# A change to a kernel

A Trainium2 kernel in raw Bass. Each change is traced through the code before it is run; then its result is given, and at the end why.

## The inputs

From the reference program:

~~~python
D_MODEL = 2048
BATCH = 1
SEQ = 256
DEPTH = 1
N_Q_HEADS = 16
N_KV_HEADS = 4
HEAD_DIM = 64
WINDOW = 128
ATTN_BLOCK = 128
N_BUCKETS = 32
MAX_DISTANCE = 128
GLA_HEADS = 4
GLA_DK = D_MODEL // 2 // GLA_HEADS
GLA_DV = D_MODEL // GLA_HEADS
GLA_LOWRANK = 16
GLA_NORMALIZER = 16.0
GLA_CHUNK = 64
D_FF = 5632
CONV_WIDTH = 3
EPS = 1e-6
NEG_INF = -1e30
ATTN_Q_W = N_Q_HEADS * HEAD_DIM
ATTN_KV_W = N_KV_HEADS * HEAD_DIM
GLA_K_W = GLA_HEADS * GLA_DK
GLA_V_W = GLA_HEADS * GLA_DV
IN_SPLITS = (ATTN_Q_W, ATTN_KV_W, ATTN_KV_W, GLA_K_W, GLA_K_W, GLA_V_W, GLA_V_W, GLA_LOWRANK, D_MODEL, D_MODEL)
D_IN = sum(IN_SPLITS)
kernel_name = "hybrid_swa_sink_gla_convffn_adaln"
_drawn_inputs = setup_inputs
def setup_inputs(seed: int = 0) -> dict:
    key = jax.random.key(seed)
    ks = jax.random.split(key, 24)
    f32 = jnp.float32
    L, D = DEPTH, D_MODEL
    def nrm(k, shape, scale):
        return jax.random.normal(k, shape, f32) * scale
    return {
        "x": nrm(ks[0], (BATCH, SEQ, D), 1.0),
        "c": nrm(ks[1], (BATCH, D), 1.0),
        "rel_bias_table": nrm(ks[2], (N_BUCKETS, N_Q_HEADS), 0.5),
        "w_ada": nrm(ks[3], (L, D, 6 * D), D ** -0.5),
        "b_ada": nrm(ks[4], (L, 6 * D), 0.02),
        "norm1_gain": 1.0 + nrm(ks[5], (L, D), 0.02),
        "w_in": nrm(ks[6], (L, D, D_IN), D ** -0.5),
        "q_norm_gain": 1.0 + nrm(ks[7], (L, HEAD_DIM), 0.02),
        "k_norm_gain": 1.0 + nrm(ks[8], (L, HEAD_DIM), 0.02),
        "attn_sinks": nrm(ks[9], (L, N_Q_HEADS), 0.5),
        "w_gk_up": nrm(ks[10], (L, GLA_LOWRANK, GLA_K_W), GLA_LOWRANK ** -0.5),
        "b_gk": nrm(ks[11], (L, GLA_K_W), 0.02),
        "gla_norm_gain": 1.0 + nrm(ks[12], (L, GLA_DV), 0.02),
        "w_branch_attn": nrm(ks[13], (L, ATTN_Q_W, D), ATTN_Q_W ** -0.5),
        "w_branch_gla": nrm(ks[14], (L, GLA_V_W, D), GLA_V_W ** -0.5),
        "w_out": nrm(ks[15], (L, D, D), D ** -0.5),
        "norm2_gain": 1.0 + nrm(ks[16], (L, D), 0.02),
        "w_ffn_up": nrm(ks[17], (L, D, 2 * D_FF), D ** -0.5),
        "ffn_conv_w": nrm(ks[18], (L, CONV_WIDTH, 2 * D_FF), CONV_WIDTH ** -0.5),
        "ffn_conv_b": nrm(ks[19], (L, 2 * D_FF), 0.02),
        "w_ffn_down": nrm(ks[20], (L, D_FF, D), D_FF ** -0.5),
    }
def setup_inputs(seed=0):
    import zlib
    import numpy as np
    out = dict(_drawn_inputs(seed))
    spreads = {}
    factors = {'norm1_gain': 5.208,
     'q_norm_gain': 8.0,
     'k_norm_gain': 8.0,
     'attn_sinks': 200.0,
     'b_gk': 8.0,
     'gla_norm_gain': 8.0,
     'norm2_gain': 14.109,
     'ffn_conv_b': 16.573,
     'rel_bias_table': 5.2}
    for name, (base, spread) in spreads.items():
        noise = np.random.default_rng([zlib.crc32(name.encode()), seed]).standard_normal(out[name].shape)
        drawn = base * np.exp(spread * noise) if base else spread * noise
        out[name] = __import__('jax').numpy.asarray(drawn.astype(out[name].dtype))
    for name, factor in factors.items():
        out[name] = (out[name] * factor).astype(out[name].dtype)
    return out
~~~

## The kernel

This version passes the check below. Parts that the changes do not touch are left out, as marked.

~~~python
from contextlib import ExitStack
import numpy as np
import concourse.bass as bass
from concourse import mybir
F32 = mybir.dt.float32
F32R = mybir.dt.float32r
ALU = mybir.AluOpType
ACT = mybir.ActivationFunctionType
AX = mybir.AxisListType
ds = bass.ds
P = 128
D = 2048
T = 256
KT = D // P
NB = 512
NT = NB // P
HQ, HKV, DH = 16, 4, 64
NBUCKETS, MAXDIST = 32, 128
GH, DK, DV, LR, CH = 4, 256, 512, 16, 64
FF = 5632
FT = FF // P
# ... lines 22 to 25 left out
C_AQ, C_AKV, C_GQ, C_GV, C_GR, C_GLR = 0, 1024, 1536, 3584, 5632, 7680
C_GA, C_GB = 7696, 9744
SLOTS = 4
AHEAD = 4
# ... lines 30 to 37 stand in the diff
U_MERGE = 120
MERGE_UNITS = 8 + 8 + 4 + 8
U_WOUT = U_MERGE + 4 * MERGE_UNITS
U_UP = U_WOUT + 32
UP_STEPS = FF // NB
# ... lines 43 to 50 stand in the diff
    return (np.arange(NBUCKETS)[:, None] == bucket[None, :]).astype(np.float32)
class Run:
    def __init__(self, base, i=None, per=0):
        self.base, self.i, self.per = base, i, per
    def at(self, k=0):
        return self.base + k if self.i is None else self.i * self.per + (self.base + k)
    def slot(self, k):
        return (self.base + k) % SLOTS
    def landed(self, k):
        n = 16 * ((self.base + k) // SLOTS + 1)
        return n if self.i is None else self.i * (16 * self.per // SLOTS) + n
    def shifted(self, k):
        return Run(self.base + k, self.i, self.per)
class Own:
    def __init__(self, eng, sem):
        self.eng, self.sem, self.n, self.i, self.per = eng, sem, 0, None, 0
# ... lines 67 to 74 left out
        self.i, self.per, self.start = i, per, self.n
    def leave(self, turns):
        assert self.n - self.start == self.per, (self.n - self.start, self.per)
        self.n, self.i = self.start + turns * self.per, None
# ... lines 79 to 84 stand in the diff
    wo_u = wo[0].rearrange("(u k p) n -> u p k n", k=2, p=P)
    up_u = w_up[0].rearrange("(u k p) n -> u p k n", k=2, p=P)
    dn_u = w_dn[0].rearrange("(u k p) n -> u p k n", k=2, p=P)
    ada_k = w_ada[0].rearrange("(k p) n -> p k n", p=P)
# ... lines 89 to 91 left out
    def sb(name, at, shape, dt=F32):
        return nc.alloc_sbuf_tensor_at(name, shape, dt, offset=base + int(at * KB))
    h_hi = sb("h_hi", 0, [P, KT, T], F32R)
    h_lo = sb("h_lo", 16, [P, KT, T], F32R)
# ... lines 96 to 98 left out
    xT = sb("xT", 32, [P, KT, T])
    gv = sb("gv", 32, [P, GH, 2, DV])
    yg_lo = sb("yg_lo", 32, [P, KT, T], F32R)
# ... lines 102 to 107 stand in the diff
    gqk = sb("gqk", 80, [P, 2 * 8, T])
    m_hi = sb("m_hi", 80, [P, KT, T], F32R)
    vrows = sb("vrows", 96, [P, 5, P])
    lg = sb("lg", 96, [P, 8, T])
# ... lines 112 to 119 stand in the diff
    sq = sb("sq", 118, [P, NT, T])
    rstd = sb("rstd", 122, [P, NT, T])
    p1 = sb("p1", 118, [P, NT, 2 * P])
    p0 = sb("p0", 122, [P, NT, P])
    pt = sb("pt", 124, [P, 3, NB])
# ... lines 125 to 151 left out
    stage = sb("stage", 136, [P, SLOTS, 2, NB])
    w_hi = sb("w_hi", 152, [P, SLOTS, 2, NB], F32R)
    w_lo = sb("w_lo", 168, [P, SLOTS, 2, NB], F32R)
    ada = sb("ada", 184, [P, ADA_SLOTS, ADA_W])
    acc = sb("acc", 200, [P, ADA_W])
    acc_odd = sb("acc_odd", 99, [P, ADA_W])
# ... lines 158 to 163 left out
    vec = sb("vec", 205, [P, 5, P])
    def small(name, row, col, shape):
        return sb(name, 205 + (row * P + col) * 4 / KB, shape)
    a1, a2 = small("a1", 2, 88, [P, KT]), small("a2", 2, 104, [P, KT])
# ... lines 168 to 171 left out
    mod = small("mod", 4, 120, [P, 96])
# ... lines 173 to 176 left out
    ps = nc.alloc_psum_tensor("ps", [P, 2, NT, T], F32)
    b4 = nc.alloc_psum_tensor("b4", [P, NB], F32)
    b56 = nc.alloc_psum_tensor("b56", [P, NT, T], F32)
    b7 = nc.alloc_psum_tensor("b7", [P, NB], F32)
    ps_tok = ps[:].rearrange("p b j t -> p b (j t)").rearrange("p b (a n) -> p b a n", a=2)
    modp = b4[:, 0:ADA_COLS]
    hi_b4 = b4[:, T:2 * T]
    V_BADA = vec[:, 0, 0:96]
    V_G1 = vec[:, 0, 96:112]
# ... lines 186 to 191 left out
    with ExitStack() as ctx:
        def sem(name):
            return ctx.enter_context(nc.semaphore(name))
        stage_full = [sem(f"stage_full{i}") for i in range(SLOTS)]
        ada_full = [sem(f"ada_full{i}") for i in range(ADA_SLOTS)]
        hi_done = sem("hi_done")
        lo_done = sem("lo_done")
        used = sem("used")
        ps_free = [sem("ps_free0"), sem("ps_free1")]
        ada_done = sem("ada_done")
        mod_red = sem("mod_red")
        mod_ready = sem("mod_ready")
        acc_clear = sem("acc_clear")
        vec_in, x_in, misc_in = sem("vec_in"), sem("x_in"), sem("misc_in")
        consts, keep_ready = sem("consts"), sem("keep_ready")
        vec_tr, vec_ready = sem("vec_tr"), sem("vec_ready")
# ... lines 208 to 214 stand in the diff
        qk_sq, qk_sum, qk_rstd, k_ready, k_swapped = (
            sem("qk_sq"), sem("qk_sum"), sem("qk_rstd"), sem("k_ready"), sem("k_swapped"))
        scored, m_ready, exped, p_ready = sem("scored"), sem("m_ready"), sem("exped"), sem("p_ready")
# ... lines 218 to 234 left out
        act_own, dve_own, pool_own = sem("act_own"), sem("dve_own"), sem("pool_own")
        block = ctx.enter_context(nc.Block())
        @block.sync
        def _(sp):
            def load(u, k, src):
                if u.base + k >= SLOTS:
                    sp.wait_ge(lo_done, u.at(k - SLOTS + 1))
                sp.dma_start(stage[:, u.slot(k)], src).then_inc(stage_full[u.slot(k)], 16)
            def load_ada(a, k, kt, col):
                if a.base + k >= ADA_SLOTS:
                    sp.wait_ge(ada_done, a.at(k - ADA_SLOTS + 1))
                src = ada_k[:, kt, col] if isinstance(kt, int) else ada_k[:, ds(kt, 1), col].rearrange("p k n -> p (k n)")
                sp.dma_start(ada[:, a.slot(k)], src).then_inc(ada_full[a.slot(k)], 16)
            def store(b):
                sp.wait_ge(outs_ready, b + 1)
                sp.dma_start(out_t[:, :, b * NB:(b + 1) * NB], outs[:, b % 2]).then_inc(stored, 16)
            def rows(dram, n):
                return dram.rearrange("(r f) -> r f", f=n)
            sp.dma_start(vrows[0:96, 0, :], rows(b_ada[0], P)).then_inc(vec_in, 16)
            sp.dma_start(vrows[96:112, 0, :], rows(g1[0], P)).then_inc(vec_in, 16)
            sp.dma_start(vrows[112:128, 0, :], rows(c[0], P)).then_inc(vec_in, 16)
            sp.dma_start(x_tok[:], x[0].rearrange("(t p) n -> p t n", p=P)).then_inc(x_in, 16)
            sp.dma_start(vrows[0:88, 1, :], rows(conv_b[0], P)).then_inc(vec_in, 16)
            sp.dma_start(vrows[88:104, 1, :], rows(g2[0], P)).then_inc(vec_in, 16)
            sp.dma_start(vrows[104:112, 1, :], rows(bgk[0], P)).then_inc(vec_in, 16)
            sp.dma_start(vrows[112:116, 1, :], rows(ggla[0], P)).then_inc(vec_in, 16)
            for half in range(2):
                cols = slice(half * DH, (half + 1) * DH)
                sp.dma_start(vrows[116:117, 1, cols], qg).then_inc(vec_in, 16)
                sp.dma_start(vrows[117:118, 1, cols], kg).then_inc(vec_in, 16)
            for tap in range(3):
                sp.dma_start(vrows[0:88, 2 + tap, :], rows(conv_w[0, tap], P)).then_inc(vec_in, 16)
            sp.dma_start(relt[:], rel).then_inc(misc_in, 16)
            sp.dma_start(hot[:], onehot).then_inc(misc_in, 16)
            sp.dma_start(snkrow[:], sinks).then_inc(misc_in, 16)
# ... lines 270 to 289 stand in the diff
                        u = Run(unit0 + 8 * b, i, 16)
                        a = Run(KT * chunk + 4 * b, i, 8)
                        for k in range(8):
                            load(u, k, views[k][:, :, ds(i * (2 * NB) + (col0 + b * NB), NB)])
                            if k >= 4:
                                load_ada(a, k - 4, i * 8 + (4 * b + k - 4), slice(chunk * ADA_W, (chunk + 1) * ADA_W))
            two_by_two(U_GQK, w_in_u, C_GQ, 4)
            two_by_two(U_GV, w_in_u, C_GV, 5)
            two_by_two(U_GR, w_in_u, C_GR, 6)
            with sp.Fori(1, 5) as i:
                n0 = i * NB - NB
                a = Run(KT * 6, i, KT)
                kt = 0
                first = 0
# ... lines 304 to 312 left out
            sp.wait_ge(used, U_WOUT - 12)
            sp.dma_start(x1[:], xs).then_inc(x_back, 16)
# ... lines 315 to 320 left out
            for b in range(4):
                for k in range(DOWN_UNITS):
                    load(Run(U_DOWN + b * DOWN_UNITS), k, dn_u[k][:, :, b * NB:(b + 1) * NB])
# ... lines 324 to 326 left out
            sp.wait_ge(stored, 16 * 4)
        @block.gpsimd
        def _(pool):
# ... lines 330 to 332 left out
                                   pattern=[[-1, P]], channel_multiplier=1))
            own(pool.memset(ones[:], 1.0))
            own(pool.memset(halves[:], 0.0))
# ... lines 336 to 343 stand in the diff
            pool.affine_select(out=bias[:, :, 0:P], in_=bias[:, :, 0:P], compare_op=ALU.is_gt, fill=MASKED,
                               base=0, pattern=[[0, HQ], [1, P]], channel_multiplier=-1).then_inc(bias_ready, 1)
            pool.wait_ge(bias_ready, 2)
# ... lines 347 to 370 left out
        def _(act):
            own = Own(act, act_own)
            def hi(u, k):
                act.wait_ge(stage_full[u.slot(k)], u.landed(k))
                if u.base + k >= SLOTS:
                    act.wait_ge(used, u.at(k - SLOTS + 1))
                act.activation(w_hi[:, u.slot(k)], stage[:, u.slot(k)], ACT.Copy).then_inc(hi_done, 1)
            def rstd_of(dst, src, n):
                own(act.activation(dst, src, ACT.Ln, scale=1.0 / n, bias=eps[:, 0:1]))
                return act.activation(dst, dst, ACT.Exp, scale=-0.5)
            def results_out(b):
# ... lines 382 to 384 left out
                act.activation(outs[:, b % 2], b56[:].rearrange("p (a j) t -> p a (j t)", a=2), ACT.Copy).then_inc(outs_ready, 1)
            act.wait_ge(vec_ready, 1)
            act.activation(cact[:], V_C, ACT.Silu).then_inc(cact_ready, 1)
            for b in range(2):
                act.wait_ge(x_tr, 4 * (b + 1))
# ... lines 390 to 396 stand in the diff
            for k in range(4):
                hi(u, k)
            act.wait_ge(consts, 1)
            act.wait_ge(n1_sum, 1)
# ... lines 401 to 421 stand in the diff
                act.wait_ge(qk_sum, b + 1)
                rstd_of(rstd[:, 0:tiles], b56[:, 0:tiles], DH).then_inc(qk_rstd, 1)
            with act.Fori(0, 2) as i:
                for b in range(2):
                    u = Run(U_GQK + 8 * b, i, 16)
                    for k in range(AHEAD, 8 + AHEAD):
                        hi(u, k)
# ... lines 429 to 435 left out
            def probs_out(g):
                act.wait_ge(p_tr, g + 1)
                own(act.activation(pt[:, 0], b7[:], ACT.Copy))
                act.activation(pt[:, 1:3], b56[:], ACT.Copy).then_inc(pt_ready, 1)
            def attended_hi(g):
                act.wait_ge(pv_done, g + 1)
                act.activation(ya_hi[:, 2 * g:2 * g + 2].rearrange("p t (n q) -> p t n q", n=2),
                               b7[:].rearrange("p (n t q) -> p t n q", n=2, t=2), ACT.Copy).then_inc(yahi_done, 1)
            for g in range(4):
                u = Run(U_GV + 8 * g)
                hi(u, 4)
                if g == 0:
                    for m in range(8):
                        act.wait_ge(z_ps, m // 2 * 2 + 2)
                        zp = b56[:, m] if m < 4 else b7[:, (m - 4) * T:(m - 3) * T] if m < 6 else b56[:, m - 6]
                        act.activation(lg[:, m], zp, ACT.Identity, bias=V_BGK[:, m:m + 1]).then_inc(z_sb, 1)
# ... lines 452 to 457 left out
                act.activation(lnp[:], lnp[:], ACT.Ln, bias=1.0).then_inc(lnp_ready, 1)
# ... lines 459 to 480 left out
            for n in range(GH):
# ... lines 482 to 489 left out
                act.activation(at[CH:P, T + CH:T + P], b7[CH:P, T + CH:T + P], ACT.Copy).then_inc(at_sb, 1)
# ... lines 491 to 498 left out
                act.activation(osq[:], b56[:], ACT.Square).then_inc(osq_done, 1)
# ... lines 500 to 504 left out
                act.wait_ge(used, u.at(8))
                act.activation(sil[:], ps[:, (1 + n) % 2], ACT.Silu).then_inc(ps_free[(1 + n) % 2], 1)
                act.wait_ge(yt_ready, n + 1)
                act.activation(yg_hi[:, 4 * n:4 * n + 4], yt[:], ACT.Copy).then_inc(yghi_done, 1)
            with act.Fori(0, 4) as i:
                first = 0
                for b, (units, sig) in enumerate(((8, sig_a), (8, sig_b), (4, None), (8, None))):
# ... lines 512 to 514 left out
                    if sig is not None:
                        act.wait_ge(used, u.at(units))
                        act.activation(sig[:], ps[:, (1 + b) % 2], ACT.Sigmoid).then_inc(ps_free[(1 + b) % 2], 1)
                    first += units
                act.wait_ge(mrg_ready, i + 1)
                act.activation(m_hi[:, ds(i * 4, 4)], mrg[:], ACT.Copy).then_inc(mhi_done, 1)
            with act.Fori(0, 2) as i:
                for b in range(2):
# ... lines 523 to 525 left out
                    for half in range(2):
                        act.wait_ge(x1_done, i * 4 + (2 * b + half + 1))
                        act.activation(xsq2[:, 2 * half:2 * half + 2], x1[:, ds(i * 8 + (4 * b + 2 * half), 2)], ACT.Square).then_inc(x1sq_done, 1)
            act.wait_ge(n2_sum, 1)
            rstd_of(rs2[:], b7[:, 0:T], D).then_inc(n2_rstd, 1)
            for pair in range(8):
                act.wait_ge(h2f, pair + 1)
# ... lines 533 to 538 left out
            with act.Fori(0, UP_STEPS) as i:
                for b, cv in enumerate((cva, cvb)):
                    u = Run(U_UP + 8 * b, i, 16)
                    act.wait_ge(used, u.at(8))
                    for k in range(8):
                        if k < 2:
                            for j in (2 * k, 2 * k + 1):
                                col = i * NT + (b * FT + j)
                                act.activation(cv[:, j], ps[:, (1 + b) % 2, j], ACT.Identity,
                                               scale=vec[:, 4, ds(col, 1)], bias=vec[:, 1, ds(col, 1)]).then_inc(cv0, 1)
# ... lines 549 to 552 left out
                        if k == 4 and b == 1:
                            act.wait_ge(gf_done, i + 1)
                            act.activation(g_hi[:, ds(i * NT, NT)], cvb[:], ACT.Copy).then_inc(ghi_done, 1)
            for b in range(4):
                u = Run(U_DOWN + b * DOWN_UNITS)
                for k in range(8 + AHEAD if b == 0 else AHEAD, DOWN_UNITS + AHEAD):
                    if u.base + k < UNITS:
                        hi(u, k)
# ... lines 561 to 563 left out
        @block.vector
        def _(dve):
            own = Own(dve, dve_own)
            TT, TS, STT = dve.tensor_tensor, dve.tensor_scalar, dve.scalar_tensor_tensor
# ... lines 568 to 585 stand in the diff
                    kt = 2 * pair + j
                    f = STT(out=x_lo[:, kt], in0=xn(kt), scalar=shift(kt), in1=x_hi[:, kt].bitcast(F32), op0=ALU.add, op1=ALU.subtract)
                f.then_inc(ready, 1)
            dve.wait_ge(vec_tr, 5)
            own(dve.tensor_copy(vec[:, 0], b56[:, 0, 0:P]))
            dve.tensor_copy(vec[:, 1, 0:118], b56[:, 0, P:P + 118]).then_inc(vec_ready, 1)
# ... lines 592 to 599 stand in the diff
            dve.tensor_copy(xT[:, 14:16], b7[:].rearrange("p (a t) -> p a t", a=2)).then_inc(xT_dve, 1)
# ... lines 601 to 638 stand in the diff
                    STT(out=kT[:], in0=ps[:, 0, 0:2], scalar=V_KG, in1=rstd[:, 0:2], op0=ALU.mult, op1=ALU.mult).then_inc(k_ready, 1)
                    dve.tensor_copy(vt[:], ps[:, 0, 2:4]).then_inc(ps_free[0], 1)
                else:
                    dst = qT[:, 4 * (b - 1):4 * b]
# ... lines 643 to 648 stand in the diff
                    a = Run(KT * 4 + 4 * b, i, 8)
                    for k in range(AHEAD, 8 + AHEAD):
                        lo(u, k)
                        if k < 8:
                            times_c(a, k - 4, i * 8 + (4 * b + k - 4))
                    dve.wait_ge(used, u.at(8))
                    TS(gqk[:, ds(i * 8 + 4 * b, 4)], ps[:, (1 + b) % 2], 1.0, None, ALU.mult).then_inc(ps_free[(1 + b) % 2], 1)
            dve.wait_ge(glrT_ps, 2)
            dve.tensor_copy(glrT[:], b4[0:LR, T:2 * T]).then_inc(glrT_sb, 1)
            take_mod(4)
            def exponents(h):
# ... lines 660 to 665 left out
                TT(q3[:, :, 1:2], q3[:, :, 2:3], last[:, :, 1:2].broadcast_to([P, 2, 1, CH]), ALU.add).then_inc(gla_arg, 1)
            def decayed(h):
# ... lines 668 to 670 left out
                own(STT(out=qd[:], in0=qv, scalar=DK ** -0.5, in1=eg[:], op0=ALU.mult, op1=ALU.mult))
                own(TT(ki[:], kv, en[:], ALU.mult))
                own(TT(kx[:], kv[:, :, 0:3 * CH], kx[:], ALU.mult))
                own(STT(out=qx[:, :, 0:2 * CH], in0=qv[:, :, 2 * CH:T], scalar=DK ** -0.5, in1=qx[:, :, 0:2 * CH], op0=ALU.mult, op1=ALU.mult))
                STT(out=qx[:, :, 2 * CH:3 * CH], in0=qv[:, :, 3 * CH:T], scalar=DK ** -0.5, in1=qx[:, :, 2 * CH:3 * CH], op0=ALU.mult, op1=ALU.mult).then_inc(gla_ready, 1)
            def attended_lo(g):
                dve.wait_ge(yahi_done, g + 1)
                TT(ya_lo[:, 2 * g:2 * g + 2].rearrange("p t (n q) -> p t n q", n=2),
                   b7[:].rearrange("p (n t q) -> p t n q", n=2, t=2),
                   ya_hi[:, 2 * g:2 * g + 2].rearrange("p t (n q) -> p t n q", n=2).bitcast(F32), ALU.subtract).then_inc(ya_ready, 1)
            for g in range(4):
                u = Run(U_GV + 8 * g)
# ... lines 683 to 689 stand in the diff
                dve.wait_ge(keep_ready, 1)
                own(STT(out=lg[:, 2 * g:2 * g + 2], in0=lg[:, 2 * g:2 * g + 2], scalar=0.0, in1=lnp[:], op0=ALU.min, op1=ALU.subtract))
                own(dve.tensor_tensor_scan(lg[:, 2 * g], keep[:], lg[:, 2 * g], 0.0, ALU.mult, ALU.add))
                dve.tensor_tensor_scan(lg[:, 2 * g + 1], keep[:], lg[:, 2 * g + 1], 0.0, ALU.mult, ALU.add).then_inc(lg_ready, 1)
                lo(u, 6)
                times_c(a, 2, 4 * g + 2)
                lo(u, 7)
# ... lines 697 to 699 left out
                dve.wait_ge(bias_ready, 2)
                if g:
                    dve.wait_ge(p_tr, g)
                for half in range(2):
# ... lines 704 to 710 left out
                sink = snk[:, 4 * g:4 * g + 4].unsqueeze(1).broadcast_to([P, 2, NT])
                own(TT(mx[:], mx[:], sink, ALU.max))
                own(TS(nmx[:], mx[:], -1.0, None, ALU.mult))
                TT(esk[:], sink, mx[:], ALU.subtract).then_inc(m_ready, 1)
                lo(u, 8)
                times_c(a, 3, 4 * g + 3)
                lo(u, 9)
                lo(u, 10)
                dve.wait_ge(exped, g + 1)
                own(TT(rsum[:], rsum[:], esk[:], ALU.add))
                own(dve.reciprocal(rsum[:], rsum[:]))
                own(TT(p0[:], p0[:], rsum[:, 0].unsqueeze(2).broadcast_to([P, NT, P]), ALU.mult))
# ... lines 723 to 728 stand in the diff
            decayed(0)
            attended_lo(3)
            take_mod(5)
            for n in range(GH):
                par = (1 + n) % 2
# ... lines 734 to 740 stand in the diff
                    dve.wait_ge(at_ps, n + 1)
                    exponents(n + 1)
                lo(u, 6)
                times_c(a, 2, 4 * n + 2)
                lo(u, 7)
                if n < GH - 1:
                    decayed(n + 1)
                lo(u, 8)
                times_c(a, 3, 4 * n + 3)
                lo(u, 9)
                lo(u, 10)
                dve.wait_ge(rsg_ready, n + 1)
                for j in range(NT):
                    f = STT(out=yt[:, j], in0=b56[:, j], scalar=V_GG[:, j:j + 1], in1=rsg[:], op0=ALU.mult, op1=ALU.mult)
                    own.note(f) if j < NT - 1 else own(f)
                lo(u, 11)
                dve.wait_ge(ps_free[par], 6 + n // 2 + n % 2)
                TT(yt[:], yt[:], sil[:], ALU.mult).then_inc(yt_ready, 1)
# ... lines 759 to 764 stand in the diff
                kt = 0
                first = 0
                for b, (units, extra) in enumerate(((8, (1, 1, 1, 2)), (8, (1, 1, 1, 2)), (4, ()), (8, (1, 2, 1, 2)))):
                    u = Run(U_MERGE + first, i, MERGE_UNITS)
                    par = (1 + b) % 2
                    for k in range(AHEAD, units + AHEAD):
                        lo(u, k)
                        for _ in range(extra[k - 4] if k < 8 and extra else 0):
                            times_c(a, kt, kt)
                            kt += 1
                    if b >= 2:
                        dve.wait_ge(used, u.at(units))
                        dve.wait_ge(ps_free[par], i * 2 + (6 + b))
                        if b == 2:
                            TT(mrg[:], ps[:, par], sig_a[:], ALU.mult).then_inc(ps_free[par], 1)
                        else:
                            TT(mrg2[:], ps[:, par], sig_b[:], ALU.mult).then_inc(ps_free[par], 1)
                            dve.wait_ge(ps_free[1], i * 2 + 9)
                            dve.wait_ge(ps_free[0], i * 2 + 10)
                            TT(mrg[:], mrg[:], mrg2[:], ALU.add).then_inc(mrg_ready, 1)
                            dve.wait_ge(mhi_done, i + 1)
                            TT(m_lo[:, ds(i * 4, 4)], mrg[:], m_hi[:, ds(i * 4, 4)].bitcast(F32), ALU.subtract).then_inc(m_done, 1)
                    first += units
                dve.wait_ge(mod_red, i + 8)
                TT(mod[:, ds(i * 8 + 56, 8)], modp, vec[:, 0, ds(i * 8 + 56, 8)], ALU.add).then_inc(mod_ready, 1)
# ... lines 790 to 793 left out
            dve.wait_ge(mod_ready, 11)
            with dve.Fori(0, 2) as i:
                own.enter(i, 2 * 1)
                for b in range(2):
# ... lines 798 to 804 left out
                    dve.wait_ge(used, u.at(8))
# ... lines 806 to 813 left out
                    TT(sqsum[:], sqsum[:], xsq2[:, 2:4], ALU.add).then_inc(ps_free[par], 1)
# ... lines 815 to 817 left out
            dve.wait_ge(mod_ready, 12)
# ... lines 819 to 822 left out
            for pair in range(8):
                if pair >= 2:
                    dve.wait_ge(h2_ready, pair - 1)
# ... lines 826 to 833 left out
            with dve.Fori(0, UP_STEPS) as i:
                own.enter(i, 2 * 7)
                for b, cv in enumerate((cva, cvb)):
                    par = (1 + b) % 2
                    u = Run(U_UP + 8 * b, i, 16)
                    for k in range(8):
                        lo(u, 8 + AHEAD + k)
                        if k < 2:
                            tiles = (2 * k, 2 * k + 1)
# ... lines 843 to 851 left out
                        if k == 3 and b == 1:
                            dve.wait_ge(ps_free[0], i + 19)
                            dve.wait_ge(sil_done, i + 1)
                            TT(cvb[:], cva[:], cvb[:], ALU.mult).then_inc(gf_done, 1)
                        if k == 5 and b == 1:
                            dve.wait_ge(ghi_done, i + 1)
                            TT(g_lo[:, ds(i * NT, NT)], cvb[:], g_hi[:, ds(i * NT, NT)].bitcast(F32), ALU.subtract).then_inc(g_ready, 1)
                own.leave(UP_STEPS)
            for b in range(4):
# ... lines 861 to 865 left out
                dve.wait_ge(used, u.at(DOWN_UNITS))
# ... lines 867 to 870 left out
                for j in range(NT):
                    kt = 4 * b + j
                    STT(out=ytmp[:, par, j], in0=ps[:, par, j], scalar=mod[:, 5 * KT + kt:5 * KT + kt + 1], in1=x1[:, kt], op0=ALU.mult, op1=ALU.add).then_inc(y_tile, 1)
        @block.tensor
        def _(pe):
            def mm(out, lhsT, rhs, start, stop=False):
                return pe.matmul(out, lhsT, rhs, start=start, stop=stop, skip_group_check=True)
            def unit(u, k, par, xh, xl, last, kind="feature"):
                pe.wait_ge(lo_done, u.at(k + 1))
                s = u.slot(k)
                for q in range(2):
                    kt = 2 * k + q
                    end = last and q == 1
                    if kind in ("feature", "keys+values"):
                        for j in range(NT if kind == "feature" else 2):
                            cols = slice(j * P, (j + 1) * P)
                            o = ps[:, par, j]
                            mm(o, w_hi[:, s, q, cols], xh[:, kt], kt == 0 and j % 2 == 0)
                            mm(o, w_hi[:, s, q, cols], xl[:, kt], False)
                            f = mm(o, w_lo[:, s, q, cols], xh[:, kt], False, end)
                    if kind == "keys+values":
                        for t in range(2):
                            o = ps[:, par, 2 + t]
                            tok = slice(t * P, (t + 1) * P)
                            mm(o, xh[:, kt, tok], w_hi[:, s, q, T:2 * T], kt == 0 and t == 0)
                            mm(o, xl[:, kt, tok], w_hi[:, s, q, T:2 * T], False)
                            f = mm(o, xh[:, kt, tok], w_lo[:, s, q, T:2 * T], False, end)
                    if kind == "token":
                        for t in range(2):
                            o = ps_tok[:, par, t]
                            tok = slice(t * P, (t + 1) * P)
                            mm(o, xh[:, kt, tok], w_hi[:, s, q], kt == 0)
                            mm(o, xl[:, kt, tok], w_hi[:, s, q], False)
                            f = mm(o, xh[:, kt, tok], w_lo[:, s, q], False, end)
                f.then_inc(used, 1)
            def free(par, n):
                pe.wait_ge(ps_free[par], n)
            def reduce_mod(chunk):
                pe.wait_ge(ada_done, (chunk + 1) * KT)
                if chunk:
                    pe.wait_ge(mod_ready, chunk)
                sums = acc_odd if chunk in (1, 3) else acc
                for j in range(ADA_COLS):
                    f = mm(b4[:, j:j + 1], sums[:, j * P:(j + 1) * P], ones[:, 0:1], True, True)
                f.then_inc(mod_red, 1)
# ... lines 916 to 921 left out
            for kt in range(KT):
# ... lines 923 to 926 left out
                elif kt < 14:
                    dst = b56[:, kt - 10]
                else:
                    dst = b7[:, (kt - 14) * T:(kt - 13) * T]
                if kt == 8:
                    pe.wait_ge(vec_ready, 2)
# ... lines 933 to 936 left out
            pe.wait_ge(xT_dve, 3)
            mm(b4[:, 16:32], ones[0:1, :], snkrow[:], True, True).then_inc(snk_ps, 1)
            for kt in range(KT):
                if kt % 4 == 0:
# ... lines 941 to 974 stand in the diff
                tok = slice(t * P, (t + 1) * P)
                o = b4[:, T + t * LR:T + (t + 1) * LR]
                for kt in range(KT):
                    mm(o, h_hi[:, kt, tok], wgl_hi[:, kt], kt == 0)
                    mm(o, h_lo[:, kt, tok], wgl_hi[:, kt], False)
                    f = mm(o, h_hi[:, kt, tok], wgl_lo[:, kt], False, kt == KT - 1)
            f.then_inc(glr_ps, 1)
            head_sums(2)
            with pe.Fori(0, 2) as i:
                for b in range(2):
                    u = Run(U_GQK + 8 * b, i, 16)
                    free((1 + b) % 2, i + (1 + b))
# ... lines 987 to 991 left out
            def scores(g):
                for t in range(NT):
                    half = t % 2
# ... lines 995 to 1019 left out
            pe.wait_ge(k_swapped, 32)
            for g in range(4):
# ... lines 1022 to 1024 left out
                for k in range(8):
                    unit(u, k, par, h_hi, h_lo, k == 7, "token")
                    if g == 0 and k == 0:
# ... lines 1028 to 1030 left out
                        for m in range(8):
# ... lines 1032 to 1034 left out
                            mm(zp, wgk_s[:, m * P:(m + 1) * P], glrT[:], True, True).then_inc(z_ps, 1)
# ... lines 1036 to 1039 left out
                    if k == 3:
                        if g:
                            pe.wait_ge(ya_ready, g)
                        else:
                            pe.wait_ge(z_sb, 8)
                            pe.wait_ge(mod_ready, 5)
# ... lines 1046 to 1050 left out
            with pe.Fori(0, 2) as i:
                for b in range(2):
# ... lines 1053 to 1079 left out
                    pe.wait_ge(mod_ready, 6)
# ... lines 1081 to 1088 left out
            with pe.Fori(0, 4) as i:
                first = 0
# ... lines 1091 to 1097 left out
                pe.wait_ge(ada_done, i * KT + 8 * KT)
                pe.wait_ge(mod_ready, i + 7)
                for j in range(ADA_COLS):
                    f = mm(b4[:, j:j + 1], acc[:, j * P:(j + 1) * P], ones[:, 0:1], True, True)
                f.then_inc(mod_red, 1)
# ... lines 1103 to 1116 left out
            mm(b7[:, 0:T], ones[:], sqsum[:, 1], False, True).then_inc(n2_sum, 1)
# ... lines 1118 to 1159 left out
~~~

## The check

Each version is built for the chip and then run in the instruction-level simulator with its race detector on. The run must end, and the outputs must be finite and agree with the reference within bounds. A version can fail by a data race, a semaphore race, a deadlock, NaN or inf, wrong values, a read of memory that it has not written, or a refusal by the build. The simulator fills memory that was never written with NaN and refuses most reads of bytes that still belong to an earlier tile.

## Change 1, to the kernel above

~~~diff
--- before.py
+++ after.py
@@ -30,8 +30,7 @@
 ADA_SLOTS = 4
 ADA_W = 1024
 ADA_COLS = ADA_W // P
-U_AKV = 0
-U_AQ = 8
+U_AQ1 = 16
 U_GQK = 24
 U_GV = 56
 U_GR = 88
@@ -43,8 +42,10 @@
 U_DOWN = U_UP + 16 * UP_STEPS
 DOWN_UNITS = FT // 2
 UNITS = U_DOWN + 4 * DOWN_UNITS
+QK_STEPS = ((12, 16, 12), (16, 20, 16), (20, 28, 24))
+MOD_TILE = (0, 16, 8, 24, 32, 40, 48, 56, 64, 72, 80, 88)
 def one_hot_distances():
-    dist = (np.arange(2 * P - 1) - (P - 1)) % P
+    dist = P - 1 - np.arange(P)
     half = NBUCKETS // 2
     large = half + (np.log(np.maximum(dist, 1) / half) / np.log(MAXDIST / half) * (NBUCKETS - half)).astype(np.int64)
     bucket = np.where(dist < half, dist, np.minimum(large, NBUCKETS - 1))
@@ -79,6 +80,7 @@
 def layer(nc, x, c, rel, w_ada, b_ada, g1, w_in, qg, kg, sinks, wgk, bgk, ggla, wba, wbg, wo, g2,
           w_up, conv_w, conv_b, w_dn, onehot, out):
     xs = nc.dram_tensor("x_featuremajor", (P, KT, T), F32, kind="Internal").ap()
+    rel_dram = nc.dram_tensor("bias_by_distance", (HQ, P + 1, P), F32, kind="Internal").ap()
     w_in_u = w_in[0].rearrange("(u k p) n -> u p k n", k=2, p=P)
     wba_u = wba[0].rearrange("(u k p) n -> u p k n", k=2, p=P)
     wbg_u = wbg[0].rearrange("(u k p) n -> u p k n", k=2, p=P)
@@ -102,6 +104,7 @@
     bias = sb("bias", 48, [P, HQ, 2 * P])
     yg_hi = sb("yg_hi", 48, [P, KT, T], F32R)
     x_sq = sb("x_sq", 64, [P, KT, T])
+    xn = sb("xn", 64, [P, KT, T])
     ya_hi = sb("ya_hi", 64, [P, 8, T], F32R)
     ya_lo = sb("ya_lo", 72, [P, 8, T], F32R)
     x_tok = sb("x_tok", 80, [P, 2, D])
@@ -112,8 +115,9 @@
     sig_a = sb("sig_a", 96, [P, NT, T])
     sig_b = sb("sig_b", 100, [P, NT, T])
     qT = sb("qT", 104, [P, 8, T])
-    hot = sb("hot", 104, [NBUCKETS, 2 * P - 1])
-    relt = sb("relt", 105, [NBUCKETS, HQ])
+    hot = sb("hot", 104, [NBUCKETS, P])
+    relt = sb("relt", 106, [NBUCKETS, HQ])
+    rel_rows = sb("rel_rows", 80, [HQ, P])
     kT = sb("kT", 112, [P, 2, T])
     kS = sb("kS", 114, [P, 2, T])
     vt = sb("vt", 116, [P, 2, 2 * P])
@@ -208,7 +212,8 @@
         x_tr, xT_act, xT_dve, xs_out = sem("x_tr"), sem("xT_act"), sem("xT_dve"), sem("xs_out")
         xsq_done, n1_sum, n1_rstd = sem("xsq_done"), sem("n1_sum"), sem("n1_rstd")
         cact_ready = sem("cact_ready")
-        bias_ps, bias_sb, bias_ready = sem("bias_ps"), sem("bias_sb"), sem("bias_ready")
+        rel_ps, rel_sb, rel_out, bias_in, bias_ready = (
+            sem("rel_ps"), sem("rel_sb"), sem("rel_out"), sem("bias_in"), sem("bias_ready"))
         snk_ps, snk_ready = sem("snk_ps"), sem("snk_ready")
         wgl_hi_done, wgl_ready = sem("wgl_hi_done"), sem("wgl_ready")
         hf_done, hhi_done, h_ready = sem("hf_done"), sem("hhi_done"), sem("h_ready")
@@ -270,20 +275,37 @@
             sp.dma_start(wgl[:], w_in[0, :, C_GLR:C_GLR + LR].rearrange("(k p) n -> p k n", p=P)).then_inc(misc_in, 16)
             sp.dma_start(wgk_s[:], wgk[0]).then_inc(misc_in, 16)
             u = Run(0)
+            def load_half(half, b, k):
+                col = (C_AKV, C_AQ)[b]
+                load(u, 8 * half + 4 * b + k, w_in_u[4 * half + k][:, :, col:col + NB])
             for k in range(4):
-                load(u, k, w_in_u[k][:, :, C_AKV:C_AKV + NB])
+                load_half(0, 0, k)
             a = Run(0)
-            for n in range(64):
-                load_ada(a, n, n % KT, slice((n // KT) * ADA_W, (n // KT + 1) * ADA_W))
+            for n in range(4 * KT):
+                col = MOD_TILE[n // KT] * P
+                load_ada(a, n, n % KT, slice(col, col + ADA_W))
+                if n in (30, 32, 34, 36):
+                    load_half(0, 1, (n - 30) // 2)
+                if n in (50, 52, 54, 56):
+                    load_half(1, 0, (n - 50) // 2)
+                if n == 28:
+                    sp.wait_ge(rel_sb, 1)
+                    sp.dma_start(rel_dram, rel_rows[:].unsqueeze(1).broadcast_to([HQ, P + 1, P])).then_inc(rel_out, 16)
+            sp.wait_ge(xT_act, 2)
+            sp.wait_ge(xT_dve, 3)
+            sp.dma_start(xs, xT[:]).then_inc(xs_out, 16)
+            for k in range(4):
+                load_half(1, 1, k)
+            for k in range(4):
+                load(Run(U_AQ1), k, w_in_u[k][:, :, C_AQ + NB:C_AQ + 2 * NB])
+            sp.wait_ge(k_ready, 1)
+            sp.dma_start(kS[0:DH], kT[DH:P]).then_inc(k_swapped, 16)
+            sp.dma_start(kS[DH:P], kT[0:DH]).then_inc(k_swapped, 16)
             for k in range(4, 8):
-                load(u, k, w_in_u[k][:, :, C_AKV:C_AKV + NB])
-            for b in range(2):
-                for k in range(8):
-                    load(Run(U_AQ + 8 * b), k, w_in_u[k][:, :, C_AQ + b * NB:C_AQ + (b + 1) * NB])
-                if b == 0:
-                    sp.wait_ge(k_ready, 1)
-                    sp.dma_start(kS[0:DH], kT[DH:P]).then_inc(k_swapped, 16)
-                    sp.dma_start(kS[DH:P], kT[0:DH]).then_inc(k_swapped, 16)
+                load(Run(U_AQ1), k, w_in_u[k][:, :, C_AQ + NB:C_AQ + 2 * NB])
+            sp.wait_ge(rel_out, 16)
+            by_query = bass.AP(rel_dram.tensor, P - 1, [[P - 1, P], [(P + 1) * P, HQ], [1, 2 * P]])
+            sp.dma_start(bias[:], by_query).then_inc(bias_in, 16)
             def two_by_two(unit0, views, col0, chunk):
                 with sp.Fori(0, 2) as i:
                     for b in range(2):
@@ -336,8 +358,11 @@
             own(pool.memset(halves[0:DH, 0:DH], 1.0))
             own(pool.memset(halves[DH:P, DH:P], 1.0))
             pool.memset(eps[:], EPS).then_inc(consts, 1)
+            for k in range(12):
+                pool.wait_ge(hi_done, k + 1)
+                pool.tensor_tensor(w_lo[:, k % SLOTS], stage[:, k % SLOTS], w_hi[:, k % SLOTS].bitcast(F32), ALU.subtract).then_inc(lo_done, 1)
             pool.wait_ge(consts, 1)
-            pool.wait_ge(bias_sb, 2)
+            pool.wait_ge(bias_in, 16)
             pool.affine_select(out=bias[:, :, P:2 * P], in_=bias[:, :, P:2 * P], compare_op=ALU.is_ge, fill=MASKED,
                                base=0, pattern=[[0, HQ], [-1, P]], channel_multiplier=1).then_inc(bias_ready, 1)
             pool.wait_ge(bias_ready, 1)
@@ -390,7 +415,6 @@
                 act.activation(xT[:, 4 * b:4 * b + 4], ps[:, b], ACT.Copy).then_inc(xT_act, 1)
             act.wait_ge(xT_act, 2)
             act.wait_ge(xT_dve, 3)
-            act.dma_start(xs, xT[:]).then_inc(xs_out, 16)
             for b in range(4):
                 act.activation(x_sq[:, 4 * b:4 * b + 4], xT[:, 4 * b:4 * b + 4], ACT.Square).then_inc(xsq_done, 1)
             u = Run(0)
@@ -401,21 +425,24 @@
             rstd_of(rstd[:, 0], b7[:, 0:T], D).then_inc(n1_rstd, 1)
             act.wait_ge(misc_in, 16 * 5)
             act.activation(wgl_hi[:], wgl[:], ACT.Copy).then_inc(wgl_hi_done, 1)
-            act.wait_ge(bias_ps, 1)
-            by_head = ps[:].rearrange("p b j t -> p (b j t)").rearrange("p (j h) -> p h j", h=HQ)
-            act.activation(bias[:, :, P:2 * P], by_head, ACT.Copy).then_inc(bias_sb, 1)
-            act.activation(bias[:, :, 0:P], by_head, ACT.Copy).then_inc(bias_sb, 1)
-            for pair in range(8):
+            act.wait_ge(rel_ps, 1)
+            act.activation(rel_rows[:], b56[0:HQ, 0, 0:P], ACT.Copy).then_inc(rel_sb, 1)
+            def h_hi_of(pair):
                 act.wait_ge(hf_done, pair + 1)
                 for kt in (2 * pair, 2 * pair + 1):
-                    f = act.activation(h_hi[:, kt], xT[:, kt], ACT.Identity, bias=mod[:, kt:kt + 1])
+                    f = act.activation(h_hi[:, kt], xn[:, kt], ACT.Identity, bias=mod[:, kt:kt + 1])
                 f.then_inc(hhi_done, 1)
-            for b in range(3):
-                u = Run(8 * b)
-                for k in range(AHEAD, 8 + AHEAD):
+            for pair in range(4):
+                h_hi_of(pair)
+            for k in range(4, 12):
+                hi(u, k)
+            for pair in range(4, 8):
+                h_hi_of(pair)
+            for b, (first, end, done) in enumerate(QK_STEPS):
+                for k in range(first, end):
                     hi(u, k)
                 tiles = 2 if b == 0 else 4
-                act.wait_ge(used, 8 * b + 8)
+                act.wait_ge(used, done)
                 if b:
                     act.wait_ge(ps_free[(b - 1) % 2], 1)
                 act.activation(sq[:, 0:tiles], ps[:, b % 2, 0:tiles], ACT.Square).then_inc(qk_sq, 1)
@@ -568,18 +595,21 @@
             def lo(u, k):
                 dve.wait_ge(hi_done, u.at(k + 1))
                 TT(w_lo[:, u.slot(k)], stage[:, u.slot(k)], w_hi[:, u.slot(k)].bitcast(F32), ALU.subtract).then_inc(lo_done, 1)
-            def times_c(a, k, kt, to=acc):
+            def times_c(a, k, kt, to=acc, first=False):
                 dve.wait_ge(ada_full[a.slot(k)], a.landed(k))
                 if a.base + k:
                     dve.wait_ge(ada_done, a.at(k))
                 cc = cact[:, kt:kt + 1] if isinstance(kt, int) else cact[:, ds(kt, 1)]
-                STT(out=to[:], in0=ada[:, a.slot(k)], scalar=cc, in1=to[:], op0=ALU.mult, op1=ALU.add).then_inc(ada_done, 1)
+                if first:
+                    TS(to[:], ada[:, a.slot(k)], cc, None, ALU.mult).then_inc(ada_done, 1)
+                else:
+                    STT(out=to[:], in0=ada[:, a.slot(k)], scalar=cc, in1=to[:], op0=ALU.mult, op1=ALU.add).then_inc(ada_done, 1)
             def clear_acc():
                 own(dve.memset(acc[:], 0.0))
-            def take_mod(chunk, clear=acc):
+            def take_mod(chunk):
                 dve.wait_ge(mod_red, chunk + 1)
-                TT(mod[:, 8 * chunk:8 * chunk + 8], modp, V_BADA[:, 8 * chunk:8 * chunk + 8], ALU.add).then_inc(mod_ready, 1)
-                own(dve.memset(clear[:], 0.0))
+                m = slice(MOD_TILE[chunk], MOD_TILE[chunk] + ADA_COLS)
+                TT(mod[:, m], modp, V_BADA[:, m], ALU.add).then_inc(mod_ready, 1)
             def lo_of(xn, shift, x_hi, x_lo, pair, hi_there, ready):
                 dve.wait_ge(hi_there, pair + 1)
                 for j in range(2):
@@ -592,8 +622,6 @@
             own(dve.tensor_copy(vec[:, 2, 0:88], b56[:, 1, 0:88]))
             own(dve.tensor_copy(vec[:, 3, 0:88], b56[:, 1, P:P + 88]))
             dve.tensor_copy(vec[:, 4, 0:88], b56[:, 2, 0:88]).then_inc(vec_ready, 1)
-            clear_acc()
-            own(dve.memset(acc_odd[:], 0.0))
             dve.wait_ge(x_tr, 16)
             dve.tensor_copy(xT[:, 8:10], b4[:].rearrange("p (a t) -> p a t", a=2)).then_inc(xT_dve, 1)
             dve.tensor_copy(xT[:, 10:14], b56[:]).then_inc(xT_dve, 1)
@@ -601,38 +629,42 @@
             dve.wait_ge(cact_ready, 1)
             a = Run(0)
             u = Run(0)
-            for n in range(64):
-                times_c(a, n, n % KT, (acc, acc_odd)[n // KT % 2])
-                if n >= KT and n % KT == 6:
-                    chunk = n // KT - 1
-                    take_mod(chunk, (acc, acc_odd)[chunk % 2])
+            def h_parts(first, end):
+                tiles = slice(2 * first, 2 * end)
+                own(STT(out=a1[:, tiles], in0=mod[:, KT + 2 * first:KT + 2 * end], scalar=1.0, in1=vec[:, 0, 96 + 2 * first:96 + 2 * end],
+                        op0=ALU.add, op1=ALU.mult))
+                for pair in range(first, end + 1):
+                    if pair < end:
+                        for kt in (2 * pair, 2 * pair + 1):
+                            f = STT(out=xn[:, kt], in0=xT[:, kt], scalar=a1[:, kt:kt + 1], in1=rstd[:, 0], op0=ALU.mult, op1=ALU.mult)
+                        f.then_inc(hf_done, 1)
+                    if pair > first:
+                        lo_of(lambda kt: xn[:, kt], lambda kt: mod[:, kt:kt + 1], h_hi, h_lo, pair - 1, hhi_done, h_ready)
+            for n in range(4 * KT):
+                times_c(a, n, n % KT, (acc, acc_odd)[n // KT % 2], n % KT == 0)
                 if n == 10:
                     dve.wait_ge(snk_ps, 1)
                     dve.tensor_copy(snk[:], b4[:, 16:32]).then_inc(snk_ready, 1)
-                if n in (34, 35, 36, 37):
-                    lo(u, n - 34)
-                if n == 40:
+                if n == 19:
+                    take_mod(0)
+                if n == 28:
                     dve.wait_ge(wgl_hi_done, 1)
                     TT(wgl_lo[:], wgl[:], wgl_hi[:].bitcast(F32), ALU.subtract).then_inc(wgl_ready, 1)
-            dve.wait_ge(mod_red, 4)
-            TT(mod[:, 24:32], modp, V_BADA[:, 24:32], ALU.add).then_inc(mod_ready, 1)
+                if n == 35:
+                    take_mod(1)
+                    dve.wait_ge(mod_ready, 2)
+                    dve.wait_ge(n1_rstd, 1)
+                    dve.wait_ge(xsq_done, 4)
+                    h_parts(0, 4)
+                if n == 61:
+                    take_mod(2)
+            take_mod(3)
             dve.wait_ge(mod_ready, 4)
-            own(STT(out=a1[:], in0=mod[:, KT:2 * KT], scalar=1.0, in1=V_G1, op0=ALU.add, op1=ALU.mult))
-            dve.wait_ge(n1_rstd, 1)
-            dve.wait_ge(xs_out, 16)
-            dve.wait_ge(xsq_done, 4)
-            def h_lo_of(pair):
-                lo_of(lambda kt: xT[:, kt], lambda kt: mod[:, kt:kt + 1], h_hi, h_lo, pair, hhi_done, h_ready)
-            for pair in range(8):
-                for kt in (2 * pair, 2 * pair + 1):
-                    f = STT(out=xT[:, kt], in0=xT[:, kt], scalar=a1[:, kt:kt + 1], in1=rstd[:, 0], op0=ALU.mult, op1=ALU.mult)
-                f.then_inc(hf_done, 1)
-                if pair:
-                    h_lo_of(pair - 1)
-            h_lo_of(7)
-            for b in range(3):
-                u = Run(8 * b)
-                for k in range(AHEAD, 8 + AHEAD):
+            h_parts(4, 8)
+            clear_acc()
+            dve.wait_ge(lo_done, 12)
+            for b, (first, end, done) in enumerate(QK_STEPS):
+                for k in range(first, end):
                     lo(u, k)
                 dve.wait_ge(qk_rstd, b + 1)
                 if b == 0:
@@ -643,6 +675,7 @@
                     STT(out=dst, in0=ps[:, b % 2], scalar=V_QG, in1=rstd[:], op0=ALU.mult, op1=ALU.mult).then_inc(ps_free[b % 2], 1)
             dve.wait_ge(glr_ps, 1)
             dve.tensor_copy(glr[:], b4[:, T:T + 2 * LR].rearrange("p (a n) -> p a n", a=2)).then_inc(glr_sb, 1)
+            dve.wait_ge(rel_out, 16)
             with dve.Fori(0, 2) as i:
                 for b in range(2):
                     u = Run(U_GQK + 8 * b, i, 16)
@@ -683,7 +716,7 @@
                 a = Run(KT * 5 + 4 * g)
                 par = (1 + g) % 2
                 lo(u, 4)
-                times_c(a, 0, 4 * g)
+                times_c(a, 0, 4 * g, first=g == 0)
                 lo(u, 5)
                 times_c(a, 1, 4 * g + 1)
                 dve.wait_ge(lnp_ready, g + 1)
@@ -723,6 +756,7 @@
                 TT(p1[:], p1[:], rsum[:, 1].unsqueeze(2).broadcast_to([P, NT, 2 * P]), ALU.mult).then_inc(p_ready, 1)
                 lo(u, 11)
                 dve.wait_ge(used, u.at(8))
+                dve.wait_ge(xs_out, 16)
                 dve.tensor_copy(gv[:, g], ps_tok[:, par]).then_inc(ps_free[par], 1)
             dve.wait_ge(lg_ready, 4)
             exponents(0)
@@ -734,7 +768,7 @@
                 u = Run(U_GR + 8 * n)
                 a = Run(KT * 6 + 4 * n)
                 lo(u, 4)
-                times_c(a, 0, 4 * n)
+                times_c(a, 0, 4 * n, first=n == 0)
                 lo(u, 5)
                 times_c(a, 1, 4 * n + 1)
                 if n < GH - 1:
@@ -759,6 +793,7 @@
                 dve.wait_ge(yghi_done, n + 1)
                 TT(yg_lo[:, 4 * n:4 * n + 4], yt[:], yg_hi[:, 4 * n:4 * n + 4].bitcast(F32), ALU.subtract).then_inc(yg_ready, 1)
             take_mod(6)
+            clear_acc()
             with dve.Fori(0, 4) as i:
                 own.enter(i, 1)
                 a = Run(KT * 7, i, KT)
@@ -941,34 +976,35 @@
                     pe.wait_ge(xsq_done, kt // 4 + 1)
                 f = mm(b7[:, 0:T], ones[:], x_sq[:, kt], kt == 0, kt == KT - 1)
             f.then_inc(n1_sum, 1)
-            pe.wait_ge(xT_act, 2)
-            flat = ps[:].rearrange("p b j t -> p (b j t)")
-            for chunk in range(4):
-                for j in range(P):
-                    if j // 48 == chunk:
-                        f = mm(flat[:, j * HQ:(j + 1) * HQ], hot[:, P - 1 - j:2 * P - 1 - j], relt[:], True, True)
-                if chunk == 0:
-                    pe.wait_ge(snk_ready, 1)
-                if chunk == 2:
-                    f.then_inc(bias_ps, 1)
-                reduce_mod(chunk)
+            pe.wait_ge(vec_ready, 2)
+            mm(b56[0:HQ, 0, 0:P], relt[:], hot[:], True, True).then_inc(rel_ps, 1)
+            pe.wait_ge(snk_ready, 1)
+            reduce_mod(0)
+            reduce_mod(1)
             def head_sums(b):
                 pe.wait_ge(qk_sq, b + 1)
                 f = mm(b56[:, 0:2], halves[:], sq[:, 0:2], True, True)
                 if b:
                     f = mm(b56[:, 2:4], halves[:], sq[:, 2:4], True, True)
                 f.then_inc(qk_sum, 1)
-            pe.wait_ge(bias_sb, 2)
-            for b in range(3):
-                u = Run(8 * b)
-                if b == 2:
-                    free(0, 1)
-                for k in range(8):
-                    if b == 0:
-                        pe.wait_ge(h_ready, k + 1)
-                    unit(u, k, b % 2, h_hi, h_lo, k == 7, "keys+values" if b == 0 else "feature")
-                    if b and k == 0:
-                        head_sums(b - 1)
+            pe.wait_ge(xT_act, 2)
+            for half in range(2):
+                for b in range(2):
+                    for k in range(4 * half, 4 * half + 4):
+                        if b == 0:
+                            pe.wait_ge(h_ready, k + 1)
+                        unit(Run(4 * half + 4 * b), k, b, h_hi, h_lo, k == 7, "feature" if b else "keys+values")
+                        if b and k == 4:
+                            pe.wait_ge(rel_sb, 1)
+                            head_sums(0)
+                if half == 0:
+                    reduce_mod(2)
+                    reduce_mod(3)
+            free(0, 1)
+            for k in range(8):
+                unit(Run(U_AQ1), k, 0, h_hi, h_lo, k == 7)
+                if k == 0:
+                    head_sums(1)
             pe.wait_ge(wgl_ready, 1)
             pe.wait_ge(mod_ready, 4)
             for t in range(2):
~~~

### Trace

1. Hunks in order.
- Constants: U_AKV and U_AQ become U_AQ1=16. QK_STEPS and MOD_TILE are new. The one-hot shrinks to 32x128.
- DRAM `rel_dram` (16,129,128). SBUF: `xn` at 64, `rel_rows` at 80, `hot` smaller, `relt` moved to 106.
- Semaphores rel_ps, rel_sb, rel_out and bias_in replace bias_ps and bias_sb.
- SP: new load order, `rel_dram` store, xs store moved here, bias loaded by DMA.
- Pool: w_lo for units 0..11.
- ACT: `rel_rows` copy, h_hi split in two halves, QK_STEPS.
- DVE: `first` in times_c, take_mod without clear, h_parts, waits on rel_out and xs_out, two clear_acc.
- PE: one rel matmul, reduce_mod split, units interleaved over ps halves 0 and 1.

2. Does the bias gather give the right distances? `by_query` reads offset 127 + 127p + 16512h + j. The largest index within a head is 127+16129+255 = 16511, and a head holds 129*128 = 16512, so it stays in bounds. Each row repeats the 128 values, so the entry is (127-p+j) mod 128. The table holds dist = 127-m there, so dist = (p-j) mod 128. At j=128+key this is p-key; at j<128 with j>p it is p-j+128. Masked places get `affine_select`. The values match the old construction.

3. Are the rel operands legal and ordered? `mm(b56[0:HQ, 0, 0:P], relt[:], hot[:], ...)` has K=32, M=16, N=128, inside one bank. PE has already waited `xT_dve, 3`, so DVE's copies out of b56 are done. The misc_in wait for hot and relt is not among printed lines; the removed bias matmuls read the same two after the snkrow matmul too. ACT copies to `rel_rows` after rel_ps, when PE's transposes of x_tok (80..96) are over. head_sums(0), the next printed b56 writer, sits behind `pe.wait_ge(rel_sb, 1)`. gqk, which overlaps `rel_rows`, is written after `dve.wait_ge(rel_out, 16)`. `relt` at 106 falls inside qT, written much later; whether an omitted buffer sits at 106 cannot be seen.

4. DRAM order: the skill's DMA page says only a completion semaphore orders two DMAs. SP has `sp.wait_ge(rel_out, 16)` before the bias read, and Pool waits `bias_in, 16`. Both are full increments of a single DMA each.

5. Stage indices. load_half gives 8*half+4*b+k. PE uses Run(4*half+4*b) with k from 4*half: half 0 gives 0..3 and 4..7; half 1 gives base 4, k 4..7 = 8..11, then base 8 = 12..15. U_AQ1 gives 16..23, and U_GQK starts at 24. Weight rows are w_in_u[4*half+k], matching kt=2k+q. All agree.

6. lo_done has two incrementers, Pool and DVE. Can one wait be met by either? Pool makes increments 1..12, each after hi_done k+1. DVE runs `dve.wait_ge(lo_done, 12)` before its lo(12). Values up to 12 come from Pool alone and later ones from DVE alone. The w_lo slot at k=4 is rewritten after hi_done 5, which ACT gives after `used` 1, so PE is finished with it. Operands are SBUF only, as GpSimd needs.

7. Deadlock over the early part. SP at n=28 waits rel_sb; ACT gets there after n1_sum and misc_in, and PE's rel matmul needs no mod chunk. At n=30..36 loads 4..7 need lo_done 1..4, which Pool makes from hi(0..3) without h. DVE at n=19 needs mod_red 1: PE needs ada_done 16 and snk_ready (n=10). At n=35 it needs mod_red 2: ada_done 32 and mod_ready 1 exist. h_parts(0,4) needs ACT's h_hi_of(0..3), which come before hi(4).

8. Middle part. At n=50..56 loads 8..11 need lo_done 5..8, so hi(4..7), so used 1..4, so PE units 0..3 on h_ready 1..4. These precede PE's reduce_mod(2), which stands after unit 7. At n=61 take_mod(2) needs that reduce; unit 7 needs lo_done 8 from Pool. take_mod(3) follows ada_done 64. h_parts(4,8) needs ACT past hi(11), which needs used 8; unit 7 again. No cycle closes.

9. Tail. hi(12..15) need used 9..12, then ACT waits used 12: keys and values complete at unit 11. head_sums(0) follows unit 12, qk_rstd 1 lets DVE emit k_ready and ps_free[0]=1, and PE's `free(0, 1)` passes. SP loads 20..23 come after k_ready. Step three reaches hi(27); stage loads 24..27 come after the bias DMA is issued, with no wait on Pool. ps_free ends at 2 and 1, as `free((1 + b) % 2, i + (1 + b))` expects.

10. Is acc overwritten while PE reads it? Chunk 2 begins at n=32 with TS; mod_red 1 was awaited at n=19. Chunk 3 begins at n=48; mod_red 2 was awaited at n=35. Chunk 4 accumulates after clear_acc, which follows mod_red 3 and 4. Chunks 5 and 6 use first=True, after take_mod(4) and take_mod(5). Chunk 7 follows take_mod(6) and clear_acc. Successive accumulations still wait ada_done.

11. MOD_TILE: chunk 0 fills mod 0..7, chunk 1 fills 16..23, chunk 2 fills 8..15, chunk 3 fills 24..31, with SP columns from the same tuple. h_parts(0,4) reads mod 0..7 and 16..23 after `mod_ready, 2`; h_parts(4,8) waits 4. The gain slice 96..104 is V_G1's.

12. xn covers x_sq. DVE writes it after n1_rstd, hence after PE's n1_sum, and after xsq_done 4. That also orders all xT writes, since ACT waited xT_dve 3 first. rstd[:, 0] is rewritten after qk_sum 1, which follows h_ready 8. ya_hi at 64 waits pv_done, far beyond h_ready 8.

13. xT is now never overwritten in place; its next printed occupant gv waits `xs_out, 16`. The x1 reload waits a `used` count that depends on later DVE work, so the xs store has landed.

14. PSUM groups: each ps half uses its own two banks; start comes at kt==0 on the first tile per bank, and reduce_mod between halves touches only b4. Splitting by half leaves accumulation intact. DVE's b4 reads alternate with PE through mod_ready and snk_ready.

15. No fault is found in printed lines. The riskiest new access is xn over x_sq, closed by `dve.wait_ge(n1_rstd, 1)`, with the Pool/DVE sharing of lo_done next, closed by `dve.wait_ge(lo_done, 12)`. The remaining doubt is unseen placement near 106. The version should pass.

Verdict before the run: it passes the check (chance of passing: 85 in 100).

### Result

The version passed the check.

## Why change 1 passed

A near version failed with a data race:

~~~text
RaceCondition: Single-core race (core 0)
READ(mod_131) without proper synchronization with prior op WRITE(mod_131) which is DVE instruction #48, but this READ is only synchronized with DVE instructions through #46.
Prior Instruction I-3685 : DVE TensorTensor wait:S[mod_red]>=2 out=[dt.float32@mod_131_set+16:[[96, 128], [1, 8]]] in=[dt.float32@b4_set:[[512, 128], [1, 8]], dt.float32@vec_121_set+16:[[640, 128], [1, 8]]] op=AluOpType.add  update:S[mod_ready]++1
[cut]
~~~

From that version to this one:

~~~diff
--- before.py
+++ after.py
@@ -653,4 +653,5 @@
                 if n == 35:
                     take_mod(1)
+                    dve.wait_ge(mod_ready, 2)
                     dve.wait_ge(n1_rstd, 1)
                     dve.wait_ge(xsq_done, 4)
~~~

The easiest place to break is the early half of normalisation on DVE. At `n == 35`, `take_mod(1)` writes `mod[:, 16:24]`, and `h_parts(0, 4)` then reads those eight columns, as `mod[:, KT + 2 * first:KT + 2 * end]`, to form `a1`. Both are DVE instructions. `dve.wait_ge(mod_ready, 2)` between them makes the read wait for the increment attached to that write.

The near version lacks only this line. Its message names the write: the DVE TensorTensor waiting on `mod_red` >= 2, eight elements wide at `mod_131` +16, which is `take_mod(1)`. It is DVE #48, and the read is ordered only through #46. The reader is cut off; likely it is the `a1` instruction. The waits left there, `n1_rstd` and `xsq_done`, come from ACT and do not follow the `mod` write.

The deciding rule, on the Trainium skill's VectorE page, is that the DRAIN does not make a same-engine read-after-write safe; the message applies it. Before the change, all of `a1` was formed after `dve.wait_ge(mod_ready, 4)`. That wait now guards only `h_parts(4, 8)`, so the earlier read needs its own.

Whether the near version reads stale values on a chip: not run.

The trace in hindsight. Step 11 decided it: the columns read, 16 to 23, recount correctly, and it places the read "after `mod_ready, 2`", the line the near version lacks. It did not say that writer and reader share DVE, and step 15 ranked `xn` and `lo_done` as riskier. Step 3 rested on left-out lines for the `misc_in` wait and for what sits at 106; the pass settles both for the simulator, as it does the orders argued in steps 6 to 9.

To carry over. When a change moves a DVE read of a computed tile earlier than the wait that covered it, check that a wait that covers the last writer, or an explicit drain, stands before the new read, even when that writer is also on DVE.
